# A change to a kernel

A Trainium2 kernel in Tile. Each change is traced through the code before it is run; then its result is given, and at the end why.

## The inputs

From the reference program:

~~~python
D_MODEL = 1024
BATCH = 1
SEQ = 512
DEPTH = 1
GRID_W = 64
CTX_LEN = 256
EPS = 1e-6
N_MOD = 6
SSD_HEADS = 16
SSD_HEAD_DIM = 64
SSD_INNER = SSD_HEADS * SSD_HEAD_DIM
SSD_GROUPS = 2
SSD_REP = SSD_HEADS // SSD_GROUPS
SSD_STATE = 128
SSD_CONV = 5
SSD_CHUNK = 128
SSD_XBC = SSD_INNER + 2 * SSD_GROUPS * SSD_STATE
CONV_DIM = 768
CONV_WIDTH = 31
POOL_DIM = 768
POOL_WINDOWS = (2, 4, 8, 16)
POOL_GROUPS = len(POOL_WINDOWS)
POOL_GROUP_DIM = POOL_DIM // POOL_GROUPS
POOL_OUT_DIM = D_MODEL // POOL_GROUPS
N_BRANCH = 3
FFN_HIDDEN = -(-(8 * D_MODEL) // (3 * 256)) * 256
IN_WIDTHS = (SSD_INNER, SSD_XBC, 2 * SSD_HEADS, 2 * CONV_DIM, POOL_DIM, N_BRANCH * D_MODEL)
IN_DIM = sum(IN_WIDTHS)
SPLIT_POINTS = tuple(int(v) for v in np.cumsum(IN_WIDTHS)[:-1])
kernel_name = 'hybrid_ssd_conformer_pool_dit_block'
_first_inputs = setup_inputs
~~~

The reference program's inputs, by name, type and shape:

~~~text
x: float32 [1, 512, 1024]
c: float32 [1, 1024]
ctx: float32 [1, 256, 1024]
c_ctx: float32 [1024]
w_ada: float32 [1, 1024, 6144]
b_ada: float32 [1, 6144]
norm1_g: float32 [1, 1024]
norm2_g: float32 [1, 1024]
w_in: float32 [1, 1024, 7968]
ssd_conv_w: float32 [1, 5, 1536]
ssd_conv_b: float32 [1, 1536]
ssd_a_log: float32 [1, 2, 16]
ssd_dt_bias: float32 [1, 2, 16]
ssd_d: float32 [1, 16]
ssd_norm_g: float32 [1, 1024]
ssd_w_out: float32 [1, 1024, 1024]
cv_dw_w: float32 [1, 31, 768]
cv_dw_b: float32 [1, 768]
cv_ln_g: float32 [1, 768]
cv_ln_b: float32 [1, 768]
cv_w_out: float32 [1, 768, 1024]
pool_w: float32 [1, 4, 192, 256]
pool_scale: float32 [1, 1024]
w_out: float32 [1, 1024, 1024]
ffn_w_gate: float32 [1, 1024, 2816]
ffn_w_up: float32 [1, 1024, 2816]
ffn_w_down: float32 [1, 2816, 1024]
final_g: float32 [1024]
~~~

## The kernel

This version passes the check below. Parts that the changes do not touch are left out, as marked.

~~~python
from collections import deque
from contextlib import ExitStack, contextmanager
import concourse.bass as bass
import concourse.tile as tile
from concourse import mybir
from concourse._compat import with_exitstack
F32 = mybir.dt.float32
F32R = mybir.dt.float32r
AF = mybir.ActivationFunctionType
ALU = mybir.AluOpType
P = 128
T = 512
TC = 256
KT = 8
EPS = 1e-6
NFF = 22
PLAIN_HEAD = 3
PLAIN_TAIL = 1
NW = 8
NM = 3
GATES_BEFORE_LN = 5
WOUT_HALVED = 3
CONV_STEPS_EARLY = (30, 18)
CONV_STEPS_XBC = (0, 0, 0, 1, 1, 1, 2, 2, 2, 2, 2, 2)
TAILS_KEPT_XBC = (1, 1, 1, 1, 1, 0, 0, 0, 0, 0, 0, 0)
I_CV, I_PL, I_XBC, I_Z, I_G1, I_G0 = 0, 12, 26, 38, 46, 54
VEC_FIELDS = [
    ("b_ada", 48),
    ("norm1_g", 8),
    ("norm2_g", 8),
    ("final_g", 8),
    ("conv_b", 12),
    ("conv_w", 60),
    ("dw_b", 6),
    ("dw_w", 186),
    ("ln_g", 6),
    ("ln_b", 6),
    ("pool_s", 8),
    ("ssd_g", 8),
]
VEC_OFF = {}
_o = 0
for _n, _w in VEC_FIELDS:
    VEC_OFF[_n] = _o
    _o += _w
NVEC = _o
@with_exitstack
def hybrid_block(ctx, tc, x, cx, cck, cc, wad, wada, vec, prm, cst, inv, win, wdt, wcv, wpl, wso, wout, wgu, wdn, out):
    nc = tc.nc
    class Ordered:
        def __init__(self, engine):
            self.engine = engine
        def __getattr__(self, name):
            op = getattr(self.engine, name)
            return lambda *a, **k: tc.keep_in_program_order(op(*a, **k))
    V, S, PE = (Ordered(e) for e in (nc.vector, nc.scalar, nc.tensor))
    per = ctx.enter_context(tc.tile_pool(name="per", bufs=1))
    psum = ctx.enter_context(tc.tile_pool(name="psum", bufs=1, space=bass.MemoryType.PSUM))
    dram = ctx.enter_context(tc.tile_pool(name="dram", bufs=1, space=bass.MemoryType.DRAM))
    uid = [0]
    def nm(s):
        uid[0] += 1
        return f"{s}_{uid[0]}"
    def pt(pool, shape, tag, bufs, dt=F32):
        return pool.tile(shape, dt, tag=tag, name=nm(tag), bufs=bufs)
    def mmp():
        return pt(psum, [P, T], "mm", 3)
    def psp():
        return pt(psum, [P, T], "ps", 4)
    def tmp():
        return pt(per, [P, T], "tmp", 4)
    vec_t = per.tile([P, NVEC], F32, tag="vec", name="vec_t")
    def vc(field, i, n=1):
        o = VEC_OFF[field] + i
        return vec_t[:, o : o + n]
    ident = per.tile([P, P], F32, tag="ident", name="ident")
    inv_t = per.tile([P, 6, 8], F32, tag="inv", name="inv_t")
    prm_t = per.tile([P, 80], F32, tag="prm", name="prm_t")
    junk = per.tile([P, 1], F32, tag="junk", name="junk")
    mean = per.tile([P, P], F32, tag="mean", name="mean")
    V.memset(mean, 1.0 / 1024)
    eps_t = per.tile([P, 1], F32, tag="eps", name="eps_t")
    V.memset(eps_t, EPS)
    mod_l = per.tile([P, 48], F32, tag="modl", name="mod_l")
    mod_c = per.tile([P, 16], F32, tag="modc", name="mod_c")
    m1_l = per.tile([P, 8], F32, tag="m1l", name="m1_l")
    m1_c = per.tile([P, 8], F32, tag="m1c", name="m1_c")
    m2_l = per.tile([P, 8], F32, tag="m2l", name="m2_l")
    neg = per.tile([P, 22], F32, tag="neg", name="neg")
    lng_n, ssg_n, fin_n = neg[:, 0:6], neg[:, 6:14], neg[:, 14:22]
    def load_raw(src, n):
        raw = pt(per, [P, 1024], "wr", 4)
        nc.sync.dma_start(raw[:, :n], src)
        return raw
    def load_unit(src, n=1024, urgent=True):
        raw = load_raw(src, n)
        hi = pt(per, [P, 1024], "whi", 3, F32R)
        lo = pt(per, [P, 1024], "wlo", 3, F32R)
        with tc.high_priority():
            S.copy(hi[:, :n], raw[:, :n])
            if urgent:
                V.tensor_tensor(lo[:, :n], raw[:, :n], hi[:, :n], ALU.subtract)
        if not urgent:
            V.tensor_tensor(lo[:, :n], raw[:, :n], hi[:, :n], ALU.subtract)
        return hi, lo
    def split(dst_hi, dst_lo, src):
        S.copy(dst_hi, src)
        V.tensor_tensor(dst_lo, src, dst_hi, ALU.subtract)
    def mm3(o, w, col, rhs, first, last):
        hi, lo = w
        rh, rl = rhs
        PE.matmul(o, hi[:, col : col + P], rh, start=first, stop=False)
        PE.matmul(o, hi[:, col : col + P], rl, start=False, stop=False)
        PE.matmul(o, lo[:, col : col + P], rh, start=False, stop=last)
    def rnorm(ms, n, r, k=1.0, alloc=tmp):
        y0 = alloc()[:, :n]
        S.activation(y0, ms, AF.Abs_reciprocal_sqrt, bias=eps_t, scale=k)
        a = alloc()[:, :n]
        V.tensor_tensor(a, y0, y0, ALU.mult)
        V.scalar_tensor_tensor(a, ms, EPS / k, a, ALU.add, ALU.mult)
        V.scalar_tensor_tensor(r, a, 3.0 / k, y0, ALU.subtract, ALU.mult)
    def sq_acc(acc, src, first, n, q=None):
        if first:
            S.activation(acc[:, :n], src, AF.Square)
        else:
            q = (tmp() if q is None else q)[:, :n]
            S.activation(q, src, AF.Square)
            V.tensor_tensor(acc[:, :n], acc[:, :n], q, ALU.add)
    ph1 = ExitStack()
    f1 = ph1.enter_context(tc.tile_pool(name="f1", bufs=1))
    def slot_a(dt=F32):
        return pt(f1, [P, 2, T], "A", 3, dt)
    def slot_w(dt=F32, shape=None):
        return pt(f1, shape or [P, T], "W", NW, dt)
    def slot_m(dt=F32, shape=None):
        return pt(f1, shape or [P, T], "M", NM, dt)
    def slot_h(shape, dt=F32):
        return pt(f1, shape, "H", 2, dt)
    def slot_c(dt=F32):
        return pt(f1, [P, 1024], "C5", 4, dt)
    def slot_x(shape):
        return pt(per, shape, "X", 1)
    hh = []
    for t in range(KT):
        hh.append((pt(per, [P, T], "hh", 8, F32R), pt(per, [P, T], "hl", 8, F32R)))
    cck_t = per.tile([P, 48], F32, tag="cck", name="cck_t")
    cct = per.tile([P, KT, 32], F32, tag="cct", name="cct")
    nc.sync.dma_start(cck_t, cck)
    V.memset(cct, 0.0)
    S.activation(cct[:, :, 0:2], cck_t[:, 0:16].rearrange("p (k c) -> p k c", c=2), AF.Silu)
    sel = cck_t[:, 16:48]
    def norm_sum(tiles, n):
        acc = pt(per, [P, T], "sum", 1)
        for t, xt in enumerate(tiles):
            sq_acc(acc, xt, t == 0, n)
        ms = psp()[:, :n]
        PE.matmul(ms, mean, acc[:, :n], start=True, stop=True)
        r = acc[:, :n]
        rnorm(ms, n, r)
        return r
    def make_h(xt, r, m1, s1, hi, lo):
        V.scalar_tensor_tensor(xt, xt, m1, r, ALU.mult, ALU.mult)
        S.activation(xt, xt, AF.Identity, bias=s1)
        split(hi, lo, xt)
    xraw = slot_x([P, 2, KT, 256])
    raws = {}
    def ada_load(i):
        raws[i] = xraw[:, i // 2 % 2] if i % 2 == 0 else slot_h([P, KT, 256])
        nc.sync.dma_start(raws[i], wad[i])
    def first_load(u):
        pre.append((load_raw(win[u], 1024), mmp()))
    keep_warm = pt(psum, [P, 4, P], "y", 1)
    def warm(n):
        for i in range(n):
            PE.matmul(keep_warm[:, i % 4, :], mean, mean, start=True, stop=True)
    def ada_mm(i):
        raw = raws[i]
        o = psp()[:, 0:256]
        for k in range(KT):
            g = slice(32 * (k % 4), 32 * (k % 4) + 32)
            PE.matmul(o[g, :], cct[:, k, :], raw[:, k, :], start=k < 4, stop=k >= 4)
        sb = slot_m()[:, 0:256]
        S.copy(sb, o)
        return sb
    def ada_out(i, sb):
        tp = psp()
        for q in range(2):
            PE.matmul(tp[:, 2 * q : 2 * q + 2], sb[:, q * P : (q + 1) * P], sel[:, 0:2], start=True, stop=True)
        t3 = tp[:, 0:4].rearrange("p (q c) -> p q c", c=2)
        bi = 8 * (1 - i % 2) + i // 2 * 2
        V.tensor_tensor(mod_l[:, bi : bi + 2], t3[:, :, 0], vc("b_ada", bi, 2), ALU.add)
        nc.vector.tensor_tensor(mod_c[:, bi : bi + 2], t3[:, :, 1], vc("b_ada", bi, 2), ALU.add)
        if i % 2 == 0:
            hs = slice(i, i + 2)
            V.scalar_tensor_tensor(m1_l[:, hs], mod_l[:, bi : bi + 2], 1.0, vc("norm1_g", i, 2), ALU.add, ALU.mult)
            V.tensor_scalar(m1_l[:, hs], m1_l[:, hs], -0.5, None, ALU.mult)
    def first(us, ks):
        for u in us:
            for k in ks:
                mm3(pre[u][1], pre[u][0], k * P, hh[k], k == 0, k == KT - 1)
    def first_split(u):
        hi, lo = pt(per, [P, 1024], "whi", 3, F32R), pt(per, [P, 1024], "wlo", 3, F32R)
        split(hi, lo, pre[u][0])
        pre[u] = (hi, lo), pre[u][1]
    def h_scale(*ts):
        for t in ts:
            V.scalar_tensor_tensor(xs[t], xs[t], m1_l[:, t : t + 1], r, ALU.mult, ALU.mult)
    def h_shift(*ts):
        for t in ts:
            s1 = mod_l[:, t : t + 1]
            S.activation(hh[t][0], xs[t], AF.Identity, bias=s1)
        for t in ts:
            s1 = mod_l[:, t : t + 1]
            V.scalar_tensor_tensor(hh[t][1], xs[t], s1, hh[t][0], ALU.add, ALU.subtract)
    def h_full(*ts):
        for t in ts:
            S.activation(xs[t], xs[t], AF.Identity, bias=mod_l[:, t : t + 1])
    def dt_mm(ks, o, h):
        for k in ks:
            g = slice(32 * (k % 4), 32 * (k % 4) + 32)
            hk = h[k] if isinstance(h, list) else h[:, k, :]
            PE.matmul(o[g, :], wdt_t[:, 32 * k : 32 * k + 32], hk, start=k < 4, stop=k >= 4)
    nc.sync.dma_start(vec_t, vec)
    xs, pre = [], []
    ada_load(0)
    for t in range(KT):
        xs.append(slot_w())
        nc.sync.dma_start(xs[t], x[:, t, :])
    ada_load(1)
    first_load(0)
# ... lines 231 to 259 left out
    wdt_t = slot_c()[:, 0:256]
    nc.sync.dma_start(wdt_t, wdt)
    first((0,), (0, 1))
    h_scale(2, 3)
# ... lines 264 to 287 left out
    V, S, PE = nc.vector, nc.scalar, nc.tensor
    pre = [o for _, o in pre]
    V.scalar_tensor_tensor(m1_c, mod_c[:, 8:16], 1.0, vc("norm1_g", 0, 8), ALU.add, ALU.mult)
    V.tensor_scalar(m1_c, m1_c, -0.5, None, ALU.mult)
    nc.sync.dma_start(ident, cst[:, 0, :])
    V.tensor_scalar(lng_n, vc("ln_g", 0, 6), -2.0 / 3, None, ALU.mult)
    V.tensor_scalar(ssg_n, vc("ssd_g", 0, 8), -1.0, None, ALU.mult)
    V.tensor_scalar(fin_n, vc("final_g", 0, 8), -0.5, None, ALU.mult)
    nc.sync.dma_start(inv_t, inv)
    nc.sync.dma_start(prm_t, prm)
    def drain(gen):
        for _ in gen:
            pass
    @contextmanager
    def later(n):
        keep = tc.cur_priority
        tc.cur_priority = keep + n
        yield
        tc.cur_priority = keep
    def win_tile(i, bank=mmp):
        if pre:
            return pre.pop(0)
        w = load_unit(win[i])
        o = bank()
        for k in range(KT):
            mm3(o, w, k * P, hh[k], k == 0, k == KT - 1)
        return o
    mrg = dram.tile([P, KT, 2, T], F32, name="mrg")
    gat = dram.tile([P, KT, 2, T], F32, name="gat")
    zd = dram.tile([P, KT, T], F32, name="zd")
    yd = dram.tile([P, KT, T], F32, name="yd")
    ud = dram.tile([P, 6, T], F32, name="ud")
    cumd = dram.tile([2, 4, 16, P], F32, name="cumd")
    def spill_tile(i, dst, silu):
        o = win_tile(i)
        sp = tmp()
        if silu:
            S.activation(sp, o, AF.Silu)
        else:
            S.copy(sp, o)
        nc.sync.dma_start(dst, sp)
    acc_cv = [slot_a() for _ in range(3)]
    def acv(j):
        return acc_cv[j // 2][:, j % 2, :]
    def conv31(j):
        ins, accs = [], []
        for e in range(2):
            i = 2 * j + e
            u = slot_u()
            nc.sync.dma_start(u, ud[:, i, :])
            S.activation(acv(i), u, AF.Identity, bias=vc("dw_b", i), scale=vc("dw_w", i * 31 + 15))
            ins.append(u.rearrange("p (r w) -> p r w", w=64))
            accs.append(acv(i).rearrange("p (r w) -> p r w", w=64))
        for d in (s * n for n in range(1, 16) for s in (1, -1)):
            o, q = slice(max(0, -d), 64 - max(0, d)), slice(max(0, d), 64 - max(0, -d))
# ... lines 343 to 346 left out
            yield
    convs = deque()
    def conv_steps(n, ins=None):
        with ExitStack() as st:
            st.enter_context(later(100000))
            if ins is not None:
                st.enter_context(tc.issue_after(ins.ins))
            while n and convs:
                if next(convs[0], 0) == 0:
                    convs.popleft()
                else:
                    n -= 1
    def slot_u():
        return pt(f1, [P, T], "U", 2)
# ... lines 361 to 376 left out
    def glu_pair(j):
        for i in (2 * j, 2 * j + 1):
            ob = win_tile(I_CV + 2 * i)
            sg = tmp()
            S.activation(sg, ob, AF.Sigmoid)
            oa = win_tile(I_CV + 2 * i + 1)
            V.tensor_tensor(sg, oa, sg, ALU.mult)
            nc.sync.dma_start(ud[:, i, :], sg)
        convs.append(conv31(j))
    xc = slot_x([P, 4, 1024])
    def pool_tile(i, o, res):
        pad = xc[:, 2 + i % 2, :].rearrange("p (r w) -> p r w", w=64)
        nc.gpsimd.memset(pad[:, 0:4, :], 0.0)
        nc.gpsimd.memset(pad[:, 12:16, :], 0.0)
        u = o.rearrange("p (r w) -> p r w", w=64)
        S.copy(pad[:, 4:12, :], u)
# ... lines 393 to 397 left out
        def shift_add(r0, r1, d):
            V.tensor_tensor(pad[:, r0:r1, :], pad[:, r0:r1, :], pad[:, r0 + d : r1 + d, :], ALU.add)
        def put(sl, src):
            n = sl.stop - sl.start
            V.tensor_tensor(d3[sl], src, inv_t[sl, i, :].unsqueeze(2).to_broadcast([n, 8, 64]), ALU.mult)
# ... lines 403 to 432 left out
        split(hi, lo, dst)
        res.append((hi, lo))
    hc = []
    def ctx_norm():
        x3 = xc[:, 0:2, :].rearrange("p a (t n) -> p (a t) n", n=TC)
        nc.sync.dma_start(x3, cx)
        xs_c = [x3[:, t, :] for t in range(KT)]
        r = norm_sum(xs_c, TC)
        hq = [slot_h([P, 4, 2, TC], F32R) for _ in range(2)]
        for t in range(KT):
            h = hq[t // 4][:, t % 4]
            make_h(xs_c[t], r, m1_c[:, t : t + 1], mod_c[:, t : t + 1], h[:, 0, :], h[:, 1, :])
            hc.append((h[:, 0, :], h.rearrange("p a n -> p (a n)")))
    def pool_all():
        plp, waiting = [], []
        def run_pooled():
            f, m, sg = waiting.pop(0)
            f(m, sg)
        for half in range(2):
            for i in range(3 * half, 3 * half + 3):
                pool_tile(i, win_tile(I_PL + 7 * half + i - 3 * half), plp)
                if waiting:
                    run_pooled()
            praw = load_raw(wpl[half], 1024)
            pw = []
            for e in range(2):
                hi, lo = slot_w(F32R), slot_w(F32R)
                split(hi, lo, praw[:, e * T : (e + 1) * T])
                pw.append((hi, lo))
            def pooled(m, sg, pw=pw):
                oy = psp()
                for q, kt in enumerate(((0, 1), (1, 2), (3, 4), (4, 5))[m // 2]):
                    col = q * 256 + (m % 2) * P
                    mm3(oy, pw[(m // 2) % 2], col, plp[kt], q == 0, q == 1)
                gp = tmp()
                V.scalar_tensor_tensor(gp, oy, vc("pool_s", m), sg, ALU.mult, ALU.mult)
                nc.sync.dma_start(mrg[:, m, 0, :], gp)
            for m in range(4 * half, 4 * half + 4):
                o = win_tile(I_PL + 7 * half + 3 + m - 4 * half)
                sg = tmp()
                S.activation(sg, o, AF.Sigmoid)
                waiting.append((pooled, m, sg))
                if len(waiting) > 1:
                    run_pooled()
        run_pooled()
# ... lines 478 to 489 left out
    dts = f1.tile([P, 6, 32], F32, tag="dts", name="dts")
    dte = f1.tile([P, 14, 32], F32, tag="dte", name="dte")
    wdec = f1.tile([P, 6, 32], F32, tag="wdec", name="wdec")
    tri = slot_w(shape=[P, 4, P])
    nc.sync.dma_start(tri, cst[:, 1:5, :])
    u_inc, l_inc, s_gt, s_lt = (tri[:, i, :] for i in range(4))
    misc = slot_w()
# ... lines 497 to 501 left out
    sbias = f1.tile([P, 4, 32], F32, tag="sbias", name="sbias")
    msk = f1.tile([P, P], mybir.dt.int32, tag="msk", name="msk")
    V.tensor_copy(msk, s_gt)
    def dt_all():
# ... lines 506 to 525 left out
        V.reciprocal(q, q)
        V.tensor_tensor(e, e, q, ALU.mult)
        t2 = slot_w()[:, :n]
        V.tensor_tensor(t2, e, e, ALU.mult)
        V.tensor_scalar(q, t2, 1.0 / 19, None, ALU.mult)
        for c in (17, 15, 13, 11, 9, 7, 5, 3):
            V.scalar_tensor_tensor(q, q, 1.0 / c, t2, ALU.add, ALU.mult)
        V.scalar_tensor_tensor(q, q, 1.0, e, ALU.add, ALU.mult)
        V.tensor_scalar(v, v, 0.0, None, ALU.max)
        V.scalar_tensor_tensor(dts.rearrange("p z c -> p (z c)"), q, 2.0, v, ALU.mult, ALU.add)
        d4 = dts.rearrange("p z (d h) -> p d z h", d=2)
        ea4 = ea.rearrange("p (d h) -> p d h", d=2)
        for d in range(2):
            V.scalar_tensor_tensor(
                dta[:, d], d4[:, d], -1.0, ea4[:, d].unsqueeze(1).to_broadcast([P, 6, 16]), ALU.mult, ALU.mult
            )
            V.tensor_scalar(lnd[:, d], d4[:, d, 0:4], 1e-37, None, ALU.max)
        lflat = misc[:, 192:320]
        S.activation(lflat, lflat, AF.Ln)
        pc = psp()
        p3 = pc[:, :448].rearrange("p (z c) -> p z c", c=32)
        for d, (inc, st) in enumerate(((u_inc, s_gt), (l_inc, s_lt))):
            hs = slice(16 * d, 16 * d + 16)
            PE.matmul(p3[:, 0:4, hs], inc, dta[:, d, 0:4], start=True, stop=True)
            PE.matmul(p3[:, 4:10, hs], st, dta[:, d], start=True, stop=False)
            PE.matmul(p3[:, 8 + d, hs], ones, dta[:, d, 5 - d], start=False, stop=True)
        PE.matmul(
            p3[:, 10:14, :].rearrange("p z (d h) -> p z d h", d=2),
            ones,
            dta[:, :, 0:4].rearrange("p d z h -> p z d h"),
            start=True,
            stop=True,
        )
        S.activation(dte.rearrange("p z c -> p (z c)"), pc[:, :448], AF.Exp)
        V.tensor_tensor(wdec, dts, dte[:, 4:10, :], ALU.mult)
        for d, inc in enumerate((u_inc, l_inc)):
            hs = slice(16 * d, 16 * d + 16)
            V.tensor_tensor(sbias[:, :, hs], lnd[:, d], p3[:, 0:4, hs], ALU.subtract)
            pl = psp()[0:16, :]
            for z in range(4):
                PE.matmul(pl[:, z * P : (z + 1) * P], dta[:, d, z, :], inc, start=z == 0, stop=z == 3)
            row = slot_w()[0:16, :]
            S.copy(row, pl)
            nc.sync.dma_start(cumd[d].rearrange("z h l -> h z l"), row.rearrange("h (z l) -> h z l", l=P))
    dt_all()
    glu_pair(2)
    pool_all()
    bt = f1.tile([P, 2, T], F32, tag="bt", name="bt")
    ct = f1.tile([P, 2, T], F32, tag="ct", name="ct")
    btok = f1.tile([P, 4, 2, P], F32, tag="btok", name="btok")
    btokc = slot_w(shape=[P, 2, 2, P])
    xtok = slot_x([P, 4, 1024])
    pinit = f1.tile([P, 2, 1024], F32, tag="pinit", name="pinit")
    mark = [V.tensor_copy(junk, eps_t)]
    def conv5(i, pad, n):
        a = slot_c()
        S.activation(a[:, 0:n], pad[:, 0:n], AF.Identity, bias=vc("conv_b", i), scale=vc("conv_w", i * 5))
        for k in range(1, 5):
            tap = V.scalar_tensor_tensor(
                a[:, 0:n], pad[:, k : n + k], vc("conv_w", i * 5 + k), a[:, 0:n], ALU.mult, ALU.add
            )
            mark.append(tap)
        return a
    def xbc_tail(i, pad):
        if i >= 10:
            a = conv5(i, pad, T)
            S.activation(ct[:, i - 10, :], a[:, 0:T], AF.Silu)
        elif i >= 8:
            g = i - 8
            a = conv5(i, pad, 772)
            S.activation(bt[:, g, :], a[:, 0:T], AF.Silu)
            S.activation(a[:, 516:772], a[:, 516:772], AF.Silu)
            yield
            tp = psp()
            for z in range(4):
                PE.transpose(tp[:, z * P : (z + 1) * P], bt[:, g, z * P : (z + 1) * P], ident)
            S.copy(btok[:, :, g, :], tp.rearrange("p (z n) -> p z n", n=P))
            tp = psp()
            for z in range(2):
                PE.transpose(tp[:, z * P : (z + 1) * P], a[:, 516 + z * P : 516 + (z + 1) * P], ident)
            S.copy(btokc[:, :, g, :], tp[:, :TC].rearrange("p (z n) -> p z n", n=P))
        else:
            a = conv5(i, pad, 772)
            S.activation(a[:, 0:772], a[:, 0:772], AF.Silu)
            yield
            tp = psp()
            for z in range(4):
                PE.transpose(tp[:, z * P : (z + 1) * P], a[:, z * P : (z + 1) * P], ident)
            S.copy(xtok[:, :, i * P : (i + 1) * P], tp.rearrange("p (z n) -> p z n", n=P))
            tpc = psp()
            for z in range(2):
                PE.transpose(tpc[:, z * P : (z + 1) * P], a[:, 516 + z * P : 516 + (z + 1) * P], ident)
            xw = slot_w(shape=[P, 2, 2, P])
            for d in range(2):
                V.tensor_tensor(
                    xw[:, d, :, :].rearrange("p z (h c) -> p z h c", c=64),
                    tpc[:, :TC].rearrange("p (z h c) -> p z h c", h=2, c=64),
                    wdec[:, 4:6, 16 * d + 2 * i : 16 * d + 2 * i + 2].unsqueeze(3).to_broadcast([P, 2, 2, 64]),
                    ALU.mult,
                )
            st = psp()
            for d in range(2):
                for z in range(2):
                    PE.matmul(
                        st[:, d * P : (d + 1) * P], btokc[:, z, i // 4, :], xw[:, d, z, :], start=z == 0, stop=z == 1
                    )
            S.copy(pinit[:, :, i * P : (i + 1) * P], st[:, :TC].rearrange("p (d n) -> p d n", n=P))
    silb = [None]
    def load_sil(t):
        nc.sync.dma_start(t, cc[0:1, :].to_broadcast([P, 1024]))
        tc.keep_in_program_order(S.activation(t, t, AF.Silu))
        silb[0] = t
    adas = deque()
    for i in range(24):
        adas.append(((2, 4, 3)[i // 8], i % 8))
    loaded = deque()
    def ada_rest(n=99):
        while loaded and n:
            i, raw = loaded.popleft()
            V.tensor_tensor_reduce(raw, raw, silb[0], 1.0, vc("b_ada", i), ALU.mult, ALU.add, mod_l[:, i : i + 1])
            n -= 1
    def ada(n=1):
        for _ in range(n):
            if adas:
                chunk, t = adas.popleft()
                loaded.append((chunk * 8 + t, load_raw(wada[(chunk - 2) * 8 + t], 1024)))
            if len(loaded) > 1 or not adas:
                ada_rest(1)
    load_sil(f1.tile([P, 1024], F32, tag="sil1", name="sil1"))
    tails = []
    for q, i in enumerate((8, 9, 10, 11, 0, 1, 2, 3, 4, 5, 6, 7)):
        w = load_unit(win[I_XBC + q])
        o = mmp()
        for k in range(KT):
            mm3(o, w, k * P, hh[k], k == 0, k == KT - 1)
        pad = slot_c()
        nc.gpsimd.memset(pad[:, 0:2], 0.0)
        nc.gpsimd.memset(pad[:, 514:518], 0.0)
        S.copy(pad[:, 2:514], o)
        if i < 10:
            oc = mmp()
            for k in range(KT):
                ks = slice(k * P, k * P + P)
                PE.matmul(oc, w[0][:, ks], hc[k][1], start=k == 0, stop=False, skip_group_check=True)
                PE.matmul(oc[:, :TC], w[1][:, ks], hc[k][0], start=False, stop=k == KT - 1, skip_group_check=True)
            nc.gpsimd.memset(pad[:, 774:776], 0.0)
            S.copy(pad[:, 518:774], oc[:, :TC])
            V.tensor_tensor(pad[:, 518:774], oc[:, TC:], pad[:, 518:774], ALU.add)
        conv_steps(CONV_STEPS_XBC[q], mark[-1])
        ada(q > 1)
        while len(tails) > TAILS_KEPT_XBC[q]:
            drain(tails.pop(0))
        tails.append(xbc_tail(i, pad))
        next(tails[-1], None)
    for g in tails:
        drain(g)
    msq = f1.tile([P, 2, T], F32, tag="msq", name="msq")
    def ssd_gen(g):
        gs = slice(g * 512, (g + 1) * 512)
        prun = slot_h([P, 4, 512])
        def h3(ap):
            return ap.rearrange("p (h c) -> p h c", c=64)
        def bc(ap):
            return ap.unsqueeze(2).to_broadcast([P, 8, 64])
        def heads(d):
            return slice(16 * d + 8 * g, 16 * d + 8 * g + 8)
        def step(d, z, src, dst):
            xw = slot_w()
            V.tensor_tensor(h3(xw), h3(xtok[:, z, gs]), bc(wdec[:, z, heads(d)]), ALU.mult)
            sp = psp()
            PE.matmul(sp, btok[:, z, g, :], xw, start=True, stop=True)
            V.tensor_tensor(h3(dst), h3(src), bc(dte[:, 10 + z, heads(d)]), ALU.mult)
            V.tensor_tensor(dst, dst, sp, ALU.add)
        pb = {3: pinit[:, 1, gs]}
        for z in (3, 2, 1):
            pb[z - 1] = prun[:, z - 1, :]
            step(1, z, pb[z], pb[z - 1])
        yield
        pf = pinit[:, 0, gs]
        for z in range(4):
            zs = slice(z * P, (z + 1) * P)
            zc = slot_w(shape=[P, 4, P])
            nc.sync.dma_start(zc, zd[:, 4 * g : 4 * g + 4, zs])
            dec = []
            for d in range(2):
                dec.append(pt(f1, [P, 8, P], "E", 4))
                nc.sync.dma_start(
                    dec[d].rearrange("p h l -> p (h l)"),
                    cumd[d : d + 1, z, 8 * g : 8 * g + 8, :].rearrange("d h l -> d (h l)").to_broadcast([P, 1024]),
                )
            cb = psp()
            PE.matmul(cb[:, :P], bt[:, g, zs], ct[:, g, zs], start=True, stop=True)
            cbs = pt(f1, [P, P], "cbs", 1)
            S.copy(cbs, cb[:, :P])
            cbd = pt(f1, [P, 16], "cbd", 2)
            junk = pt(f1, [P, P], "cbj", 1)
            V.tensor_tensor_reduce(junk, cbs, ident, 1.0, 0.0, ALU.mult, ALU.add, cbd[:, 8:9])
            V.scalar_tensor_tensor(
                cbd[:, 0:8], dts[:, z, heads(1)], cbd[:, 8:9], prm_t[:, 64 + 8 * g : 72 + 8 * g], ALU.mult, ALU.add
            )
            xd = slot_w()
            nc.gpsimd.tensor_tensor(h3(xd), h3(xtok[:, z, gs]), bc(cbd[:, 0:8]), ALU.mult)
            v = slot_w()
            yo = psp()
            PE.matmul(yo, ct[:, g, zs], pf, start=True, stop=True)
            V.tensor_tensor(h3(v), h3(yo), bc(dte[:, z, heads(0)]), ALU.mult)
            v2 = slot_w()
            yo = psp()
            PE.matmul(yo, ct[:, g, zs], pb[z], start=True, stop=True)
            V.tensor_tensor(h3(v2), h3(yo), bc(dte[:, z, heads(1)]), ALU.mult)
            V.tensor_tensor(v, v, xd, ALU.add)
            V.tensor_tensor(v, v, v2, ALU.add)
            if z < 3:
                dst = prun[:, 3, :] if z % 2 == 0 else pinit[:, 0, gs]
                step(0, z, pf, dst)
                pf = dst
            y = pt(psum, [P, 4, P], "y", 1)
            for q in range(4):
                PE.matmul(
                    y[:, q, :], v[:, q * P : (q + 1) * P], ident, start=q == 0, stop=False, is_transpose=True
                )
            for d in range(2):
                for j in range(8):
                    c = 16 * d + 8 * g + j
                    S.activation(dec[d][:, j, :], dec[d][:, j, :], AF.Identity, bias=sbias[:, z, c : c + 1])
            wt = dec[0]
            V.copy_predicated(wt, msk.unsqueeze(1).to_broadcast([P, 8, P]), dec[1])
            wf = wt.rearrange("p h l -> p (h l)")
            S.activation(wf, wf, AF.Exp)
            V.tensor_tensor(wt, wt, cbs.unsqueeze(1).to_broadcast([P, 8, P]), ALU.mult)
            for j in range(8):
                PE.matmul(
                    y[64 * (j % 2) : 64 * (j % 2) + 64, j // 2, :],
                    xtok[:, z, g * 512 + j * 64 : g * 512 + j * 64 + 64],
                    wt[:, j, :],
                    start=False,
                    stop=j > 5,
                )
            V.tensor_tensor(zc, y, zc, ALU.mult)
            sq = slot_w(shape=[P, 4, P])
            S.activation(sq, zc, AF.Square)
            V.tensor_tensor(sq[:, 0:2, :], sq[:, 0:2, :], sq[:, 2:4, :], ALU.add)
            V.tensor_tensor(sq[:, 0, :], sq[:, 0, :], sq[:, 1, :], ALU.add)
            ms = psp()
            PE.matmul(ms[:, :P], mean, sq[:, 0, :], start=True, stop=True)
            S.copy(msq[:, g, zs], ms[:, :P])
            nc.sync.dma_start(yd[:, 4 * g : 4 * g + 4, zs], zc)
            yield
    gens = [ssd_gen(0), ssd_gen(1)]
    for g in gens:
        next(g)
    with later(3000):
        for m in range(8):
            spill_tile(I_Z + m, zd[:, m, :], True)
    def gate_tiles(ms):
        for m in ms:
            spill_tile(I_G1 + m, gat[:, m, 1, :], False)
            spill_tile(I_G0 + m, gat[:, m, 0, :], False)
            ada(m % 4 == 3)
    with later(6000):
        gate_tiles(range(GATES_BEFORE_LN))
    conv_steps(1000, mark[-1])
    with later(4000):
        cv_norm()
    with later(7000):
        gate_tiles(range(GATES_BEFORE_LN, 8))
    with later(100000):
        cvy = []
        for j in range(6):
            f = slot_u()
            S.activation(f, acv(j), AF.Silu, bias=vc("ln_b", j), scale=lng_n[:, j : j + 1])
            p = slot_c(F32R) if j < 3 else slot_a(F32R).rearrange("p a b -> p (a b)")
            hi, lo = p[:, 0:T], p[:, T : 2 * T]
            split(hi, lo, f)
            cvy.append((hi, lo))
    with later(9000):
        for m in range(8):
            w = load_unit(wcv[m], 768)
            oc = mmp()
            for k in range(6):
                mm3(oc, w, k * P, cvy[k], k == 0, k == 5)
            sp = tmp()
            S.copy(sp, oc)
            nc.sync.dma_start(mrg[:, m, 1, :], sp)
            ada(m % 2)
    for z in range(4):
        for g in gens:
            next(g)
    tc.cur_priority += 20000
    y_hl = []
    for t in range(KT):
        f = slot_w()
        nc.sync.dma_start(f, yd[:, t, :])
        if t % 4 == 0:
            rnorm(msq[:, t // 4, :], T, msq[:, t // 4, :], 2.0, slot_u)
        V.scalar_tensor_tensor(f, f, ssg_n[:, t : t + 1], msq[:, t // 4, :], ALU.mult, ALU.mult)
        hi, lo = pt(per, [P, T], "hh", 8, F32R), pt(per, [P, T], "hl", 8, F32R)
        split(hi, lo, f)
        y_hl.append((hi, lo))
    mg = []
    for m in range(2):
        a = slot_h([P, 4, T], F32R)
        mg += [(a[:, 0, :], a[:, 1, :]), (a[:, 2, :], a[:, 3, :])]
    for m in range(4):
        mg.append((slot_w(F32R), slot_w(F32R)))
    for m in range(8):
        w = load_unit(wso[m])
        o = mmp()
        for k in range(KT):
            mm3(o, w, k * P, y_hl[k], k == 0, k == KT - 1)
        ga, mo = slot_a(), slot_c().rearrange("p (a b) -> p a b", b=T)
        nc.sync.dma_start(ga, gat[:, m])
        nc.sync.dma_start(mo, mrg[:, m])
        S.activation(ga, ga, AF.Sigmoid)
        V.tensor_tensor(mo[:, 1, :], mo[:, 1, :], ga[:, 1, :], ALU.mult)
        V.tensor_tensor(mo[:, 0, :], mo[:, 0, :], mo[:, 1, :], ALU.add)
        V.tensor_tensor(ga[:, 0, :], o, ga[:, 0, :], ALU.mult)
        V.tensor_tensor(mo[:, 0, :], mo[:, 0, :], ga[:, 0, :], ALU.add)
        mr = mo[:, 0, :]
        split(mg[m][0], mg[m][1], mr)
        ada(1)
        if m == 7:
            ada_rest()
    x1 = slot_x([P, KT, T])
    acc = pt(per, [P, T], "sum", 1)
    halves = (slice(0, T // 2), slice(T // 2, T))
    whole = (slice(0, T),)
    def project(o, ws, rhs, sl):
        n = sum(kn for _, kn in ws)
        q = 0
        for w, kn in ws:
            for k in range(kn):
                mm3(o[:, sl], w, k * P, tuple(a[:, sl] for a in rhs[q]), q == 0, q == n - 1)
                q += 1
    def residual(m, o, gate, base, sl, q, ms=None):
        V.scalar_tensor_tensor(x1[:, m, sl], o[:, sl], gate, base[:, sl], ALU.mult, ALU.add)
        if ms is None:
            sq_acc(acc[:, sl], x1[:, m, sl], m == 0, sl.stop - sl.start, q)
        else:
            S.activation(q[:, sl], x1[:, m, sl], AF.Square)
            PE.matmul(ms, mean, q[:, sl], start=False, stop=True)
    def rms_head(sl):
        ms = psp()[:, : sl.stop - sl.start]
        PE.matmul(ms, mean, acc[:, sl], start=True, stop=False)
        return ms
    def rms_tail(ms, sl):
        rnorm(ms, sl.stop - sl.start, acc[:, sl])
    def wout_tile(m):
        if m % 2 == 0:
            xp.append(slot_a())
            nc.sync.dma_start(xp[-1], x[:, m : m + 2, :])
        return load_unit(wout[m]), mmp()
    xp, up = [], []
    nh = 8 - WOUT_HALVED
    V.scalar_tensor_tensor(m2_l, mod_l[:, 32:40], 1.0, vc("norm2_g", 0, 8), ALU.add, ALU.mult)
    V.tensor_scalar(m2_l, m2_l, -0.5, None, ALU.mult)
    tc.keep_in_program_order(S.activation(junk, eps_t, AF.Abs_reciprocal_sqrt))
    def prescale(m, sl):
        if m % 2 == 0 and sl.start == 0:
            up.append(slot_c())
        u = up[m // 2][:, (m % 2) * T : (m % 2 + 1) * T]
        S.activation(u[:, sl], x1[:, m, sl], AF.Copy, scale=m2_l[:, m : m + 1])
    pair = [wout_tile(m) for m in range(2)]
    for ks in (range(KT - 1), (KT - 1,)):
        for w, o in pair:
            for k in ks:
                mm3(o, w, k * P, mg[k], k == 0, k == KT - 1)
    for m in range(nh):
        if m < 2:
            o = pair[m][1]
        else:
            w, o = wout_tile(m)
            project(o, [(w, KT)], mg, whole[0])
        residual(m, o, mod_l[:, 16 + m : 17 + m], xp[m // 2][:, m % 2, :], whole[0], slot_m())
        prescale(m, whole[0])
    last = [wout_tile(m) for m in range(nh, 8)]
    h2 = [(pt(per, [P, T], "hh", 8, F32R), pt(per, [P, T], "hl", 8, F32R)) for _ in range(KT)]
    def h2_half(ms, sl):
        rms_tail(ms, sl)
        for t in range(KT):
            u = up[t // 2][:, (t % 2) * T : (t % 2 + 1) * T][:, sl]
            s1 = mod_l[:, 24 + t : 25 + t]
            V.tensor_tensor(u, u, acc[:, sl], ALU.mult)
            S.activation(h2[t][0][:, sl], u, AF.Identity, bias=s1)
            V.scalar_tensor_tensor(h2[t][1][:, sl], u, s1, h2[t][0][:, sl], ALU.add, ALU.subtract)
    for sl in halves:
        for m, (w, o) in zip(range(nh, 8), last):
            ms = rms_head(sl) if m == 7 else None
            project(o, [(w, KT)], mg, sl)
            with tc.high_priority():
                residual(m, o, mod_l[:, 16 + m : 17 + m], xp[m // 2][:, m % 2, :], sl, slot_m(), ms)
            prescale(m, sl)
        h2_half(ms, sl)
    tc.keep_in_program_order(S.activation(junk, eps_t, AF.Silu))
    ph1.close()
    f2 = ctx.enter_context(tc.tile_pool(name="f2", bufs=1))
    def ffn_unit(u):
        w = load_unit(wgu[u // 2, :, (u % 2) * 1024 : (u % 2 + 1) * 1024], urgent=u > 2)
        return w, mmp() if u > 2 else psp()
    first = [ffn_unit(u) for u in range(3)]
    for sl in halves:
        for k in range(KT):
            for (hi, _), o in first:
                for i in range(2):
                    PE.matmul(o[:, sl], hi[:, k * P : (k + 1) * P], h2[k][i][:, sl], start=k + i == 0, stop=False)
        for (_, lo), o in first:
            for k in range(KT):
                PE.matmul(o[:, sl], lo[:, k * P : (k + 1) * P], h2[k][0][:, sl], start=False, stop=k == KT - 1)
    hid = []
    def plain(u):
        if u < 3:
            return first[u][1]
        w, o = ffn_unit(u)
        project(o, [(w, KT)], h2, whole[0])
        return o
    def gated(up, sg):
        h = pt(f2, [P, T], "hid", NFF)
        V.tensor_tensor(h, up, sg, ALU.mult)
        hid.append(h)
    def plain_pair(i):
        sg = tmp()
        S.activation(sg, plain(2 * i), AF.Silu)
        gated(plain(2 * i + 1), sg)
    H = T // 2
    left, right = slice(0, H), slice(H, T)
    def half_tiles(k0, sl):
        return [tuple(a[:, sl] for a in h2[k0 + k]) for k in range(4)]
    def quad(tag, bufs, dt=F32):
        return pt(f2, [P, 4, H], tag, bufs, dt)
    def token_sums():
        full = []
        for q in range(4):
            full.append(pt(f2, [P, 2, T], ("shi", "slo")[q % 2], 4))
            for e in range(2):
                V.tensor_tensor(full[q][:, e, :], *h2[2 * q + e], ALU.add)
        made = []
        def put(dst, fn):
            for q in range(2):
                V.tensor_tensor(dst[:, 2 * q : 2 * q + 2, :], *fn(q), ALU.subtract)
            hi, lo = quad("T", 8, F32R), quad("T", 8, F32R)
            split(hi, lo, dst)
            made.append([(hi[:, k, :], lo[:, k, :]) for k in range(4)])
            return dst
        t3 = put(quad("S", 2), lambda q: (full[q + 2][:, :, right], full[q][:, :, right]))
# ... lines 970 to 973 left out
    def fast_pair(i):
        g, u = (load_raw(wgu[i, :, e * 1024 : (e + 1) * 1024], 1024) for e in range(2))
        c = slice(0, T), slice(T, 2 * T)
        sa, sb = pt(f2, [P, 2 * T], "S", 2), pt(f2, [P, 2 * T], "S", 2)
        def parts(src, n, tag=None):
            if tag is None:
                hi, lo = pt(per, [P, 1024], "whi", 3, F32R), pt(per, [P, 1024], "wlo", 3, F32R)
            else:
                hi, lo = pt(f2, [P, 1024], "shi", 4, F32R), pt(f2, [P, 1024], "slo", 4, F32R)
            split(hi[:, :n], lo[:, :n], src)
            return hi, lo
# ... lines 985 to 994 left out
        def product(o, w, base, rhs, first):
            for k in range(4):
                cs = slice(base + k * P, base + (k + 1) * P)
                for n, (x, y) in enumerate(((w[0], 0), (w[0], 1), (w[1], 0))):
                    PE.matmul(
                        o[:, left], x[:, cs], rhs[k][y],
                        start=first and k + n == 0, stop=k == 3 and n == 2, skip_group_check=True,
                    )
        def p1():
            product(b1, wa, 0, x11, True)
            with tc.high_priority():
                S.copy(gt[:, left], b1[:, left])
        def p7():
            product(b2, ws, 0, d3, True)
            with tc.high_priority():
                S.copy(ut[:, right], b2[:, left])
        def p6():
            product(b1, ws, T, d2, False)
            with tc.high_priority():
                S.copy(ut[:, left], b1[:, left])
        def p2():
            product(b3, wa, T, x21, True)
            with tc.high_priority():
                V.tensor_tensor(gt[:, left], gt[:, left], b3[:, left], ALU.add)
                S.activation(gt[:, left], gt[:, left], AF.Silu)
        def p5():
            product(b1, wt, 0, d1, False)
            with tc.high_priority():
                V.tensor_tensor(ut[:, right], ut[:, right], b1[:, left], ALU.add)
        def p4():
            product(b2, wu, 0, d4, False)
            with tc.high_priority():
                V.tensor_tensor(ut[:, left], ut[:, left], b2[:, left], ALU.add)
        def p3():
            product(b1, wt, T, x22, False)
            with tc.high_priority():
                S.activation(gt[:, right], b1[:, left], AF.Silu)
                gated(ut, gt)
# ... lines 1033 to 1039 left out
    load_sil(f2.tile([P, 1024], F32, tag="sil", name="sil_f"))
    adas.extend((5, q) for q in range(8))
    tail = ()
    for i in range(PLAIN_HEAD, NFF - PLAIN_TAIL):
        head, nxt = fast_pair(i)
        for n in range(4):
            head[n]()
            if n < len(tail):
                tail[n]()
        tail = nxt
# ... lines 1050 to 1054 left out
    for q in range(NFF // 2):
# ... lines 1056 to 1058 left out
        for e in range(2):
# ... lines 1060 to 1063 left out
            split(hi, lo, hid[2 * q + e])
            hs.append((hi, lo))
    hid = hs
    acc = pt(per, [P, T], "sum", 1)
    ada(1)
    for m in range(8):
        ada(1)
        o = mmp()
        ws = [(load_unit(wdn[m, :, k0 * P : (k0 + kn) * P], kn * P), kn) for k0, kn in ((0, 8), (8, 8), (16, 6))]
        for sl in halves if m == 7 else whole:
# ... lines 1074 to 1081 left out
            for q in range(4):
# ... lines 1083 to 1085 left out
                )
                nc.sync.dma_start(out[:, 2 * q : 2 * q + 2, sl], ot)
def _layout(inputs):
    import numpy as np
    f = {k: np.asarray(v) for k, v in inputs.items()}
    def ch(v):
        v = np.asarray(v).reshape(-1, P)
        return v.T
    def act(a):
        return np.ascontiguousarray(a.T.reshape(-1, P, a.shape[0]).transpose(1, 0, 2))
    def tiles(w):
        k, n = w.shape
        t = w.reshape(k // P, P, n // P, P).transpose(2, 1, 0, 3)
        return np.ascontiguousarray(t.reshape(n // P, P, k))
# ... lines 1100 to 1107 left out
    d["cc"] = np.ascontiguousarray(np.stack([f["c"][0], f["c_ctx"]]))
    d["wada"] = np.ascontiguousarray(f["w_ada"][0][:, 2048:].T.reshape(32, P, 1024))
    k = np.arange(P)
    cw = f["ssd_conv_w"][0].reshape(5, 12, P).transpose(2, 1, 0).reshape(P, 60)
# ... lines 1112 to 1143 left out
    order += [4896 + i * P for i in range(8)]
    win = np.empty((len(order), P, 1024), np.float32)
    for i, o in enumerate(order):
        win[i] = wt[:, o : o + P].reshape(8, P, P).transpose(1, 0, 2).reshape(P, 1024)
# ... lines 1148 to 1166 left out
_ORDER = [
    "x", "cx", "cck", "cc", "wad", "wada", "vec", "prm", "cst", "inv", "win", "wdt", "wcv", "wpl", "wso", "wout", "wgu", "wdn",
]
def kernel(**inputs):
# ... lines 1171 to 1176 left out
    for name in _ORDER:
        a = np.ascontiguousarray(d[name])
        arrays[f"in_{name}_dram"] = a
        args.append(
            nc.dram_tensor(f"in_{name}_dram", a.shape, mybir.dt.from_np(a.dtype), kind="ExternalInput").ap()
        )
    args.append(nc.dram_tensor("out_0_dram", (P, KT, T), F32, kind="ExternalOutput").ap())
# ... lines 1184 to 1189 left out
~~~

## The check

Each version is built for the chip and then run in the instruction-level simulator with its race detector on. The run must end, and the outputs must be finite and agree with the reference within bounds. A version can fail by a data race, a semaphore race, a deadlock, NaN or inf, wrong values, a read of memory that it has not written, or a refusal by the build. The simulator fills memory that was never written with NaN and refuses most reads of bytes that still belong to an earlier tile. Tile gives a tile its slot at its first write; tiles of one tag take their slots in the order in which the code first writes them, while other ready work may be reordered; a deadlock over slots is found when the kernel is built.

## Change 1, to the kernel above

~~~diff
--- before.py
+++ after.py
@@ -89,7 +89,7 @@
     neg = per.tile([P, 22], F32, tag="neg", name="neg")
     lng_n, ssg_n, fin_n = neg[:, 0:6], neg[:, 6:14], neg[:, 14:22]
     def load_raw(src, n):
-        raw = pt(per, [P, 1024], "wr", 4)
+        raw = pt(per, [P, 1024], "wr", 3)
         nc.sync.dma_start(raw[:, :n], src)
         return raw
     def load_unit(src, n=1024, urgent=True):
@@ -638,19 +638,19 @@
     adas = deque()
     for i in range(24):
         adas.append(((2, 4, 3)[i // 8], i % 8))
-    loaded = deque()
-    def ada_rest(n=99):
-        while loaded and n:
-            i, raw = loaded.popleft()
+    loaded = []
+    def ada_rest():
+        while loaded:
+            i, raw = loaded.pop()
             V.tensor_tensor_reduce(raw, raw, silb[0], 1.0, vc("b_ada", i), ALU.mult, ALU.add, mod_l[:, i : i + 1])
-            n -= 1
     def ada(n=1):
         for _ in range(n):
+            ada_rest()
             if adas:
                 chunk, t = adas.popleft()
-                loaded.append((chunk * 8 + t, load_raw(wada[(chunk - 2) * 8 + t], 1024)))
-            if len(loaded) > 1 or not adas:
-                ada_rest(1)
+                raw = pt(per, [P, 1024], "ar", 1)
+                nc.gpsimd.dma_start(raw, wada[(chunk - 2) * 8 + t])
+                loaded.append((chunk * 8 + t, raw))
     load_sil(f1.tile([P, 1024], F32, tag="sil1", name="sil1"))
     tails = []
     for q, i in enumerate((8, 9, 10, 11, 0, 1, 2, 3, 4, 5, 6, 7)):
@@ -672,7 +672,7 @@
             S.copy(pad[:, 518:774], oc[:, :TC])
             V.tensor_tensor(pad[:, 518:774], oc[:, TC:], pad[:, 518:774], ALU.add)
         conv_steps(CONV_STEPS_XBC[q], mark[-1])
-        ada(q > 1)
+        ada(q > 2)
         while len(tails) > TAILS_KEPT_XBC[q]:
             drain(tails.pop(0))
         tails.append(xbc_tail(i, pad))
@@ -781,7 +781,7 @@
         for m in ms:
             spill_tile(I_G1 + m, gat[:, m, 1, :], False)
             spill_tile(I_G0 + m, gat[:, m, 0, :], False)
-            ada(m % 4 == 3)
+            ada(m % 2)
     with later(6000):
         gate_tiles(range(GATES_BEFORE_LN))
     conv_steps(1000, mark[-1])
@@ -834,8 +834,8 @@
         for k in range(KT):
             mm3(o, w, k * P, y_hl[k], k == 0, k == KT - 1)
         ga, mo = slot_a(), slot_c().rearrange("p (a b) -> p a b", b=T)
-        nc.sync.dma_start(ga, gat[:, m])
-        nc.sync.dma_start(mo, mrg[:, m])
+        nc.gpsimd.dma_start(ga, gat[:, m])
+        nc.gpsimd.dma_start(mo, mrg[:, m])
         S.activation(ga, ga, AF.Sigmoid)
         V.tensor_tensor(mo[:, 1, :], mo[:, 1, :], ga[:, 1, :], ALU.mult)
         V.tensor_tensor(mo[:, 0, :], mo[:, 0, :], mo[:, 1, :], ALU.add)
@@ -843,7 +843,7 @@
         V.tensor_tensor(mo[:, 0, :], mo[:, 0, :], ga[:, 0, :], ALU.add)
         mr = mo[:, 0, :]
         split(mg[m][0], mg[m][1], mr)
-        ada(1)
+        ada(m < 7)
         if m == 7:
             ada_rest()
     x1 = slot_x([P, KT, T])
~~~

### Trace

1. The hunks, in order.
 - `load_raw`: tag `wr` in pool `per` goes from 4 to 3 slots of 4096 B.
 - `ada`/`ada_rest`: `loaded` becomes a list. `ada` first flushes, then loads one chunk. The load goes to a new tag `ar` (pool `per`, one slot, 4096 B) through `nc.gpsimd.dma_start`.
 - xbc loop: `ada(q > 1)` becomes `ada(q > 2)`.
 - `gate_tiles`: `ada(m % 4 == 3)` becomes `ada(m % 2)`.
 - wso loop: the loads of `ga` and `mo` move from the sync to the gpsimd queue.
 - wso loop end: `ada(1)` becomes `ada(m < 7)`; `ada_rest()` at `m == 7` stays.

2. Does `wr` with three slots lock up? In the head, `first_load(u)` pairs each raw with an `mmp()` bank, and `mm` has 3 bufs. Only `first_load(0)` is printed; lines 231 to 259 are left out. The raw is released by `split(hi, lo, pre[u][0])`, which precedes the matmuls using the split. A fourth raw, if any, could take slot 0 once unit 0 is split. In `load_unit` a raw dies at the `lo` subtraction, so program order needs one slot. The largest printed simultaneous hold is `fast_pair`, with `g, u` together: two slots. The next pair's `g` takes the third slot and its `u` waits for the older `g` or `u`, whichever is released first; their readers come earlier in the code. Their exact lines, 985 to 994, are left out. In the first three `ffn_unit` calls (`urgent` false for u = 0, 1, 2), three raws may be live until their subtractions, and those do not need a fourth raw. The old code also let `loaded` keep up to two `wr` slots between `ada` calls; those no longer compete. Nothing printed needs four.

3. Does the count of `ada` calls still cover 24 chunks? Before: q = 2..11 gives 10, m = 3 and 7 gives 2, the wcv loop `ada(m % 2)` gives 4, wso gives 8, for 24. After: q = 3..11 gives 9; `gate_tiles(range(5))` gives m = 1, 3, and `range(5, 8)` gives m = 5, 7, so 4; wcv gives 4; wso m = 0..6 gives 7. The total is again 24. `range(True)` and `range(False)` are legal in Python.

4. First trip: q = 3, `ada_rest()` finds an empty list, chunk (2, 0) loads, index 16, source `wada[0]`. Middle trip: q = 4 reduces column 16 of `mod_l`, then loads (2, 1). Last trips: wso m = 6 reduces the 23rd and loads (3, 7), index 31, source `wada[15]`. At m = 7 `ada(False)` does nothing, and `ada_rest()` reduces column 31. All of 16..39 are written before `m2_l` reads 32:40, before `residual` reads `16 + m`, and before `h2_half` reads `24 + t`. No column is read unwritten.

5. Does the second use, `adas.extend((5, q) ...)`, finish? `loaded` is empty there by step 4. The printed calls are one before the m loop and one at the top of each of 8 trips. The first loads column 40; m = 0 reduces 40 and loads 41; m = 3 reduces 43 and loads 44; m = 6 reduces 46 and loads 47; m = 7 reduces 47. So column 40 + m is made at the top of trip m, as it was before: old m = 0 loaded a second chunk and reduced the first, old m = 7 reduced the last through `not adas`. Lines 1074 to 1081, where the gate would be used, are left out, but the column available at each trip is unchanged. Extra calls in left-out lines would only move this earlier.

6. Could the single `ar` slot deadlock or be overwritten early? Tile i+1 is first written by the DMA traced after `V.tensor_tensor_reduce(raw, raw, silb[0], ...)` of tile i. That reduce needs tile i's DMA, `silb[0]`, `vc("b_ada", i)` and a free column of `mod_l`. None depends on tile i+1 or anything traced after it. `later(...)` only delays priority. On the Pool queue the DMA of i+1 may stall later Pool memsets behind a Vector reduce, but the reduce waits on no memset traced later. Tile's dependency tracking supplies the wait on the DMA and the release. `pop()` from the end is harmless, since the list never holds more than one entry.

7. `silb[0]`: the f1 copy `sil1` serves the first 24; `load_sil(f2...)` rebinds before the last 8 are extended. The final f1 reduce is traced at wso m = 7, ahead of `ph1.close()`. That ordering leaves no use of `sil1` after its pool closes.

8. Are the moved DMAs ordered against their data? `gat[:, m, ...]` is written by sync DMAs in `spill_tile`, `mrg[:, m, 0]` in `pooled`, `mrg[:, m, 1]` in the wcv loop. The Trainium skill (DMA page) says that queue placement orders nothing and that only the full completion semaphore does. These are Tile DRAM tiles, so the read-after-write edge across queues is made by Tile. `ga` covers `[P, 2, T]`, both halves written for every m in 0..7. Source and destination are fp32, shapes match, 128 partitions lead both sides, and no transpose is asked, so the gpsimd queue is legal. Sharing the Vector port only delays descriptors.

9. Space: `wr` loses 4096 B and `ar` adds 4096 B, both in `per`, a net of 0. Does the software queue lack its ring? The printed tags total roughly 100352 + 4700 B in `per` and 122240 B in `f1`, about 227300 B, above 208 KiB (212992) but under 224 KiB (229376). The skill's SBUF page puts 16 KiB of software-DGE ring in that gap. So the ring's reservation must be small or otherwise handled in `kernel`, whose set-up lines are left out. The printed lines do not show a refusal; the doubt remains, as the passing version prints no gpsimd DMA. The transfers are simple 128-row copies, 4096 contiguous bytes per row.

10. Weighing. Chunk counts, slot release and DRAM ordering close. The riskiest new access is the gpsimd DMA into the lone `ar` slot, closed by `ada_rest()` ahead of it in `ada`. The residual risk is the software-DGE ring under a nearly full SBUF, and after that a scheduling surprise with three `wr` slots. The forecast is a pass.

Verdict before the run: it passes the check (chance of passing: 82 in 100).

### Result

The version passed the check. It also gave the right result on a Trainium2 chip.

## Why change 1 passed

A near version read memory that it had not written, or went out of bounds:

~~~text
RuntimeError: Attempt to read data for sbuf tensor mod_l_72 (id: 13) accessed memory that's uninitialized
~~~

From that version to this one:

~~~diff
--- before.py
+++ after.py
@@ -673,5 +673,5 @@
             V.tensor_tensor(pad[:, 518:774], oc[:, TC:], pad[:, 518:774], ALU.add)
         conv_steps(CONV_STEPS_XBC[q], mark[-1])
-        ada(q > 3)
+        ada(q > 2)
         while len(tails) > TAILS_KEPT_XBC[q]:
             drain(tails.pop(0))
~~~

It holds because the 24 chunks queued in `adas` meet exactly 24 calls that load one. `ada(q > 2)` gives 9 (q = 3 to 11), `ada(m % 2)` in `gate_tiles` gives 4 (m = 1, 3, 5, 7), the same call in the `wcv` loop gives 4, and `ada(m < 7)` gives 7. Each call first flushes the previous chunk through `ada_rest()`, and the `ada_rest()` at `m == 7` reduces the last one.

The near version had `ada(q > 3)`: 8 calls there, 23 in all. The queue order is chunk 2, then 4, then 3, so the entry left over is `(3, 7)`, column 31 of `mod_l`. Columns 16 to 23 and 32 to 39 were complete, so `residual` and `m2_l` were served. The first read that lacked its bytes is likely `s1 = mod_l[:, 24 + t : 25 + t]` in `h2_half` at t = 7. The message names only `mod_l_72` as uninitialized, not the column or the reader. In the printed code that leftover would be loaded only by the `ada(1)` before the last loop and reduced by the one in its first trip, too late for `h2_half`.

The deciding rule comes from the code and the message: Tile orders a read after writes already traced, and cannot supply a write the code has not yet made.

The trace in hindsight. The forecast was right. Step 3 decided it: 9 + 4 + 4 + 7 = 24 recounts correctly, and step 4 places the last load, column 31, at m = 6 and its reduce at m = 7. One side remark of step 2 is false: the old `loaded` held at most one `wr` slot between `ada` calls, since `ada_rest(1)` ran inside the call as soon as it held two; the step's conclusion does not rest on it. Step 10 ranks the lone `ar` slot as riskiest, while the near run broke on the count. The result settles step 9's doubt: its sum of about 227300 bytes recounts, and the kernel built and ran right on the chip with the gpsimd loads. It also settles the lock-up question of step 2 for three `wr` slots. Steps 2, 5 and 9 rested partly on left-out lines: the head, `fast_pair`, the last loop's body and the set-up in `kernel`.

To carry over. When a change moves the calls that take work from a queue, count the calls on every loop against the queued entries, and check that the last entry is also flushed before its first reader.
